# A change to a kernel

A Trainium2 kernel in raw Bass. Each change is traced through the code before it is run; then its result is given, and at the end why.

## The inputs

From the reference program:

~~~python
D_MODEL = 1024
BATCH = 1
SEQ = 1024
DEPTH = 1
DEC_BATCH = 1
DEC_SEQ = 1024
PAST_LEN = 128
HEAD_DIM = 64
HEADS_PER_GROUP = 4
ATTN_PATTERNS = ((128, 1), (512, 4), (2048, 16))
N_ATTN_HEADS = HEADS_PER_GROUP * len(ATTN_PATTERNS)
ATTN_WIDTH = N_ATTN_HEADS * HEAD_DIM
ATTN_OUT_WIDTH = HEADS_PER_GROUP * HEAD_DIM
ROPE_DIM = HEAD_DIM // 4
ROPE_THETA = 500000.0
POOL_WINDOWS = (2, 4, 8, 16)
POOL_WIDTH = D_MODEL // 2
POOL_GROUP = POOL_WIDTH // len(POOL_WINDOWS)
IN_WIDTH = POOL_WIDTH + 3 * ATTN_WIDTH
D_FF = -(-8 * D_MODEL // (3 * 256)) * 256
BLOCK_Q = 64
NORM_EPS = 1e-6
kernel_name = "gated_pool_dilated_attn_encoder"
_drawn_inputs = setup_inputs
def setup_inputs(seed: int = 0) -> dict:
    key = jax.random.key(seed)
    ks = jax.random.split(key, 18)
    f32 = jnp.float32
    def dense(k, shape, fan_in):
        return jax.random.normal(k, shape, f32) * (fan_in ** -0.5)
    def gain(k, shape):
        return 1.0 + 0.05 * jax.random.normal(k, shape, f32)
    return {
        "x_prompt": jax.random.normal(ks[0], (BATCH, SEQ, D_MODEL), f32),
        "x_sample": jax.random.normal(ks[1], (DEC_BATCH, DEC_SEQ, D_MODEL), f32),
        "norm_mix": gain(ks[2], (DEPTH, D_MODEL)),
        "w_in": dense(ks[3], (DEPTH, D_MODEL, IN_WIDTH), D_MODEL),
        "pool_maps": dense(ks[4], (DEPTH, len(POOL_WINDOWS), POOL_GROUP, POOL_GROUP), POOL_GROUP),
        "pool_scale": gain(ks[5], (DEPTH, POOL_WIDTH)),
        "w_up_pool": dense(ks[6], (DEPTH, POOL_WIDTH, D_MODEL), POOL_WIDTH),
        "w_up_attn": dense(ks[7], (DEPTH, ATTN_OUT_WIDTH, D_MODEL), ATTN_OUT_WIDTH),
        "w_gate": dense(ks[8], (DEPTH, D_MODEL, 2 * D_MODEL), D_MODEL),
        "b_gate": 0.02 * jax.random.normal(ks[9], (DEPTH, 2 * D_MODEL), f32),
        "w_out": dense(ks[10], (DEPTH, D_MODEL, D_MODEL), D_MODEL),
        "norm_ffn": gain(ks[11], (DEPTH, D_MODEL)),
        "w_ffn_gate": dense(ks[12], (DEPTH, D_MODEL, D_FF), D_MODEL),
        "w_ffn_up": dense(ks[13], (DEPTH, D_MODEL, D_FF), D_MODEL),
        "w_ffn_down": dense(ks[14], (DEPTH, D_FF, D_MODEL), D_FF),
        "norm_final": gain(ks[15], (D_MODEL,)),
    }
def setup_inputs(seed=0):
    import zlib
    import numpy as np
    out = dict(_drawn_inputs(seed))
    spreads = {}
    factors = {'b_gate': 8.0}
    for name, (base, spread) in spreads.items():
        noise = np.random.default_rng([zlib.crc32(name.encode()), seed]).standard_normal(out[name].shape)
        drawn = base * np.exp(spread * noise) if base else spread * noise
        out[name] = __import__('jax').numpy.asarray(drawn.astype(out[name].dtype))
    for name, factor in factors.items():
        out[name] = (out[name] * factor).astype(out[name].dtype)
    return out
~~~

## The kernel

This version passes the check below. Parts that the changes do not touch are left out, as marked.

~~~python
from contextlib import ExitStack
import numpy as np
import concourse.bass as bass
from concourse import mybir
F32 = mybir.dt.float32
F32R = mybir.dt.float32r
ALU = mybir.AluOpType
ACT = mybir.ActivationFunctionType
AX_X = mybir.AxisListType.X
P = 128
SEQS, T, D = 2, 1024, 1024
KD = D // P
TT = T // P
H2 = 512
HEAD, HPG, GROUPS = 64, 4, 3
# ... lines 16 to 42 left out
DOWN = (("A11", 0, True, ((0, 0),)), ("S1", 1, True, ((1, 1),)), ("S2", 0, False, ((0, 1),)),
        ("S4", 1, False, ((0, 1),)), ("S3", 0, False, ((1, 0), (1, 1))), ("A12", 1, True, ((0, 0),)),
        ("A22", 0, True, ((1, 0),)))
OUT_ADDS = 2 * TT
ADDED_BY = [OUT_ADDS + 4 * sum(len(p[3]) for p in DOWN[:o]) for o in range(len(DOWN) + 1)]
# ... lines 48 to 51 left out
FINAL = ((4, 6, 0, 2, 5, 7, 1, 3), (0, 2, 4, 6, 1, 3, 5, 7))
# ... lines 53 to 115 left out
IN_FRONT = 9
FIRST_PARTS = ([(part, p) for p in range(4) for part in ("A11", "A12")]
               + [("S2", 0), ("A22", 0), ("S2", 1), ("S2", 3), ("S2", 2)] + [("S1", p) for p in range(4)]
               + [("S3", p) for p in (0, 1, 3, 2)] + [("A22", p) for p in (1, 2, 3)] + [("S4", p) for p in range(4)])
FIRST_BANKS = (0, 1, 6, 2, 3, 4, 5, 7, 1, 2, 3, 4, 5, 7, 2, 3, 4, 7, 5, 4, 2, 7, 5, 4, 7, 5, 4, 7)
PARTS_AT = (FIRST_PARTS, [(part, p) for p in range(4) for part in TR_ORDER])
PART_AT = [{key: f for f, key in enumerate(parts)} for parts in PARTS_AT]
TILES_AT = [{key: n for n, key in enumerate(keys)} for keys in ([(p, e) for e in range(2) for p in range(4)],
                                                              [(p, e) for p in range(4) for e in range(2)])]
def place(s, m):
    return m if s or m >= len(OPENING) else PLACE[m]
def placed(s, k):
    return k if s or k >= len(OPENING) else OPENING[k]
def mix_count(s, part, p):
    c = ("S1", "S2", "S3", "S4").index(part)
    if s:
        return 4 * p + c + 1
    return (2 * p + 1, 2 * p + 2, 7 + p, 10 + p)[c]
def tr_bank(s, n):
    return TR_BANK[n] if s else FIRST_BANKS[n]
EARLY = {1: (0,)}
# ... lines 137 to 142 stand in the diff
LEAD = 3
def slot_of(s, m):
    if m < FRONT:
        return (2, 3, 1, 0)[place(s, m) % RING]
    return RING if m == FRONT else (1, 0, 2, 3)[(m - FRONT - 1) % RING]
PER_SEQ = {
    "ssx_ready": 8, "stdx_ready": 8, "ss_ready": 16, "std_ready": 16, "xn_ready": 16, "mix_made": 11, "tr_full": 28, "shi_ready": 28, "s_ready": 28,
    "fill_full": 16, "a21_ready": 5, "sum_made": 20, "hi2_ready": 31, "pure_ready": 21, "low_ready": 10,
    "t_made": PAIR_SUMS + 4 * KC, "thi_ready": N_OPS, "t_ready": N_OPS, "prod_done": N_OPS,
    "p1_copied": N_PAIRS, "sums_done": 5 * N_PAIRS,
    "rope_read": 24, "qk_ready": 24, "c11_copied": N_VP + N_SPILL, "vt_full": 12, "vst_ready": 12,
    "s_full": N_DUOS, "masked": 2 * N_DUOS, "far_zero": 4, "negmax_ready": N_DUOS, "p_ready": N_DUOS, "pt_full": N_DUOS,
    "pt_ready": N_DUOS, "o_full": N_QUADS, "o_ready": N_QUADS,
    "pooled_ready": 8, "mix_hi_ready": 4,
    "mixed_ready": 4, "diff_ready": 1, "weight_ready": 1, "coef_ready": 1, "coef_hi": 1, "coef_split": 1, "sel_ready": 1, "cT_zero": 1, "cT_full": 1, "cT_ready": 1,
    "ct_full": 12, "ct_read": 12, "two_merged": 4, "merged": 2,
    "mhi_ready": 2, "mT_ready": 2,
    "wu_hi_ready": 2 * TT, "wu_ready": 2 * TT, "up_full": 4 * TT, "sig_ready": 2 * TT, "a_read": 2 * TT, "b_read": 2 * TT,
    "y_sum": TT, "yhi_ready": TT, "y_ready": TT, "wo_hi_ready": N_WO, "wo_ready": N_WO, "wo_used": 21,
    "out_full": OUT_ADDS, "x_added": OUT_ADDS + 32,
    "silu_done": 2 * FF_PAIRS, "ff_done": 2 * FF_PAIRS, "ff_mixed": 2 * FF_PAIRS,
    "dhi_ready": 7 * KC, "d_ready": 7 * KC, "down_full": 21, "fin_ready": TT,
# ... lines 165 to 170 left out
DMA_SEMS.update({f"tiles_stored{q}": 2 for q in range(4)})
# ... lines 172 to 182 left out
def due(name, s, n):
    step = 16 if name in DMA_SEMS else 1
    return (s * PER_SEQ[name] + n) * step
# ... lines 186 to 209 left out
class Chain:
    def __init__(self, eng, sem):
        self.eng, self.sem, self.n = eng, sem, 0
    def link(self, ins):
        self.n += 1
        ins.then_inc(self.sem, 1)
        self.eng.wait_ge(self.sem, self.n)
def encoder(nc, x, w_in, maps, w_up_pool, w_up_attn, w_gate, w_out, w_fg, w_fu, w_fd,
# ... lines 218 to 220 left out
    with ctx:
        def sem(name):
            return ctx.enter_context(nc.semaphore(name))
# ... lines 224 to 228 left out
        XR = 4 * SP_
        WR = XR + 32768
# ... lines 231 to 233 left out
        X = at("X", XR, [TT, D])
# ... lines 235 to 237 left out
        xb = [[[at(f"xb{s}_{p}_{e}", o, [D]) for e, o in enumerate(os)] for p, os in enumerate(xb_at[s])] for s in range(SEQS)]
# ... lines 239 to 242 left out
        mixed1 = [[[at(f"mixed1_{s}_{p}_{c}", o, [4, P]) for c, o in enumerate(os)] for p, os in enumerate(mixed_at[s])]
                  for s in range(SEQS)]
        gain1 = [at(f"gain1_{s}", (EX + 8192, S3_ + 24576)[s], [D]) for s in range(SEQS)]
        squares1 = [at(f"squares1_{s}", (XR + 4096, S3_ + 20480)[s], [D]) for s in range(SEQS)]
# ... lines 247 to 269 left out
        upp = [at(f"upp{r}", WX + 4096 * r, [D]) for r in range(2)]
        folded = at("folded", WX + 8192, [D])
# ... lines 272 to 285 left out
        Y = at("Y", 0, [4, 7, D], F32R)
        wo_raw = [at(f"wo_raw{r}", o, [D]) for r, o in enumerate((WX, WX + 4096, EX + 4096))]
        wo_at = (WX + 8192, WR + 24576, WR + 8192)
        wo_hi = [at(f"wo_hi{r}", o, [D], F32R) for r, o in enumerate(wo_at)]
        wo_lo = [at(f"wo_lo{r}", o + 4096, [D], F32R) for r, o in enumerate(wo_at)]
        xn2 = [at(f"xn2_{p}", WR + 16384 * (1 - p % 2), [2, D]) for p in range(4)]
# ... lines 292 to 296 left out
        gain2, squares2 = at("gain2", SR, [D]), at("squares2", S3_, [D])
        squares2_last = at("squares2_last", WR + 4096, [D])
        act_f = [at(f"act_f{r}", WR + 8192 * r, [2, 2, H2]) for r in range(2)]
        comb = [at(f"comb{c}", WR + 32768 + 2048 * c, [H2]) for c in range(2)]
        r_at = [[S2_, S2_ + 2048, WX + 16384, WX + 18432, SR, SR + 2048, SR + 4096] + [WR + 2048 * n for n in range(4)],
                [4096 + 2048 * k for k in range(KC)], [4096 + 22528 + 2048 * k for k in range(KC)]]
        R = [[at(f"R{r}_{k}", o, [H2]) for k, o in enumerate(r_at[r])] for r in range(3)]
        d_raw = [at(f"d_raw{r}", WX + 2048 * r, [H2]) for r in range(4)]
        d_at = (WR + 8192, WR + 12288, WX + 8192, WX + 12288)
        d_hi = [at(f"d_hi{r}", o, [H2], F32R) for r, o in enumerate(d_at)]
        d_lo = [at(f"d_lo{r}", o + 2048, [H2], F32R) for r, o in enumerate(d_at)]
        g_fin, squares3 = at("g_fin", WR + 32768, [D]), at("squares3", S3_ + 16384, [D])
        g_odd, squares4 = at("g_odd", WR, [D]), at("squares4", WR + 4096, [D])
        off = [SR + 6144]
        def small(name, shape):
            n = int(np.prod(shape)) * 4
            o = off[0]
            off[0] = o + (n + 31) // 32 * 32
            return at(name, o, shape)
        ident_sb = small("ident_sb", [P])
        p_scale, b_g, edge_sb = small("p_scale", [4]), small("b_g", [16]), small("edge_sb", [4, 16])
# ... lines 318 to 326 stand in the diff
        upp_in = [sem(f"upp_in{r}") for r in range(2)]
        sems = {name: sem(name) for name in PER_SEQ}
        (ssx_ready, stdx_ready, ss_ready, std_ready, xn_ready, mix_made, tr_full, shi_ready, s_ready,
         fill_full, a21_ready, sum_made, hi2_ready, pure_ready, low_ready, t_made, thi_ready, t_ready, prod_done,
         p1_copied, sums_done, rope_read, qk_ready, vt_full, vst_ready, s_full, masked, far_zero,
         negmax_ready, p_ready, pt_full, pt_ready, o_full, o_ready, pooled_ready,
         mix_hi_ready, mixed_ready, diff_ready, weight_ready, coef_ready, coef_hi, coef_split, sel_ready, cT_zero, cT_full,
         cT_ready, ct_full, ct_read, two_merged, merged, mhi_ready,
         mT_ready, wu_hi_ready, wu_ready, up_full, sig_ready, a_read, b_read, y_sum, yhi_ready, y_ready, wo_hi_ready,
         wo_ready, wo_used, out_full, x_added, silu_done, ff_done, ff_mixed, dhi_ready, d_ready, down_full, fin_ready,
         wraw_half, tab_in, godd_in, mask_in, gmix_in, gffn_in, gfin_in, uh_in, mix_stored, xr_in, st_in) = (
            sems[name] for name in PER_SEQ if not name[-1].isdigit() and name != "c11_copied")
        c11_copied = sems["c11_copied"]
        (wraw_in, qk_stored, qa_in, va_in, gst_stored, ot_in, o_stored, st_stored, wu_in, gl_in, ff_stored, a12_stored) = (
            [sems[f"{name}{r}"] for r in range(2)] for name in (
                "wraw_in", "qk_stored", "qa_in", "va_in", "gst_stored", "ot_in", "o_stored", "st_stored", "wu_in", "gl_in",
                "ff_stored", "a12_stored"))
        wo_in = [sems[f"wo_in{r}"] for r in range(3)]
        xl_in, xh_in, tiles_stored, ml_in, r_in, d_in = (
            [sems[f"{name}{r}"] for r in range(4)]
            for name in ("xl_in", "xh_in", "tiles_stored", "ml_in", "r_in", "d_in"))
# ... lines 348 to 362 left out
        def parts_of(xs):
            return [a[:, c * H2:(c + 1) * H2].rearrange("p (k c) -> p k c", c=P) for a in xs for c in range(2)]
        def natural(a, g):
            return a.rearrange("p (i r) -> p r i", r=DIL[g])
        def by_residue(p, h):
            return oT[p].rearrange("p (r i) -> p r i", r=DIL[p // 2])[:, :, half(h, DIL[p // 2])]
        def half(h, parts=1):
            return slice(h * H2 // parts, (h + 1) * H2 // parts)
        def quarter_at(p, part, j):
            if p:
                i = QUARTERS.index(part)
                return ps[:, 4 + i, :].rearrange("p (k c) -> p k c", c=P), slice(0, 4), FILLS.index((p, i)) + 1
            c = 256 * (part[2] == "2")
            b = 7 if part[1] == "2" else 6
            return (ps[:, b, c:c + 256].rearrange("p (k c) -> p k c", c=P), slice(2 * j, 2 * j + 2),
                    2 * j + (1 if b == 7 else 2))
        x_t = x.rearrange("s (t p) d -> s t p d", p=P)
        out_t = out.rearrange("s (t p) d -> s t p d", p=P)
        block = ctx.enter_context(nc.Block())
        @block.sync
        def _(sp):
# ... lines 384 to 389 left out
            def pair_columns(n):
# ... lines 391 to 398 left out
                if n < FF0:
                    j = n - SPILL0 - 2
                    return (w_gate_c, P * j), (w_gate_c, D + P * j)
# ... lines 402 to 409 left out
            def store_out(s, n):
                sp.wait_ge(fin_ready, due("fin_ready", s, n + 1))
                sp.dma_start(out_t[s, FINAL[s][n]], X[:, FINAL[s][n], :]).then_inc(tiles_stored[n // 2], 16)
# ... lines 413 to 429 left out
            def last_tokens(s):
                if s:
# ... lines 432 to 437 left out
                    sp.wait_ge(tiles_stored[0], due("tiles_stored0", s, 0))
# ... lines 439 to 452 left out
            def store_v(s, g, c):
                h, j = RESULTS[c]
                sp.wait_ge(vst_ready, due("vst_ready", s, 4 * g + c + 1))
                sp.dma_start(v_rows[g, half(h), P * j:P * j + P].rearrange("(b p) c -> p b c", p=P), vst[c][:, :, :]
                             ).then_inc(v_stored[g], 16)
            def store_spill(s, n, c):
# ... lines 459 to 463 left out
                sp.dma_start(sp_rows[2 * (n - SPILL0) + j][:, half(h)], gst[c % 2][:, :]).then_inc(gst_stored[c % 2], 16)
# ... lines 465 to 472 left out
            def load_v(s, p):
                g, c = p // 2, slice(P * (p % 2), P * (p % 2 + 1))
# ... lines 475 to 501 left out
            def load_channels(s, e):
# ... lines 503 to 510 left out
                dst, src = (Uh[:, 8:8 + H2 + 8], slice(0, H2 + 8)) if h == 0 else (Uh[:, 0:8 + H2], slice(H2 - 8, T))
                sp.dma_start(dst, sp_rows[g][:, src]).then_inc(uh_in, 16)
            def store_mix(s, e):
                g, h = POOL_JOBS[e]
                sp.wait_ge(pooled_ready, due("pooled_ready", s, e + 1))
                sp.dma_start(mix_rows[g][:, half(h)], Uh[:, 8:8 + H2]).then_inc(mix_stored, 16)
# ... lines 517 to 538 left out
            def load_up(s, j):
# ... lines 540 to 543 left out
                c = slice(P * j, P * j + P)
# ... lines 545 to 558 left out
            def store_part(i, part, src, stored):
                sp.dma_start(d_rows[PARTS.index(part), i], src).then_inc(stored, 16)
# ... lines 561 to 575 left out
            def load_rows(s, m):
# ... lines 577 to 592 left out
                sp.dma_start(R[r][k][:, :], w_fd_r[c * KC + k][:, half(j)]).then_inc(r_in[q % 4], 16)
            def load_part(s, m):
# ... lines 595 to 598 left out
                sp.dma_start(d_raw[r][:, :], d_rows[PARTS.index(DOWN[o][0]), k]).then_inc(d_in[r], 16)
            for s in range(SEQS):
# ... lines 601 to 606 left out
                for m in range(FRONT):
# ... lines 608 to 613 left out
                    if o == 0 and (1 if s else 2) <= n < FF0 - 1:
                        sp.wait_ge(t_ready, due("t_ready", s, place(s, 7 * n - 1) + 1))
                        if s and n == 1:
                            sp.wait_ge(fin_ready, due("fin_ready", s, 0))
# ... lines 618 to 624 left out
                    if n >= SPILL0 and o in (3, 5, 6):
                        store_spill(s, n, (3, 5, 6).index(o))
# ... lines 627 to 686 left out
                for op in range(4, N_WO):
                    if op < 8:
                        for t in (2 * op - 8, 2 * op - 7):
                            sp.dma_start(X[:, t, :], x_t[s, t]).then_inc(xr_in, 16)
                    load_out(s, op)
                for h in range(2):
                    sp.wait_ge(wo_ready, due("wo_ready", s, N_WO - 2 + h))
                    for j, (w, c) in enumerate(pair_columns(FF0)):
                        rows = slice(4 * h, 4 * h + 4)
                        sp.dma_start(wraw_of(s, FF0)[:, rows, j, :], w[:, rows, c:c + P]
                                     ).then_inc(wraw_in[FF0 % 2] if h else wraw_half, 16)
                sp.wait_ge(x_added, due("x_added", s, OUT_ADDS))
# ... lines 699 to 701 left out
                    for n in (FF0 + 2 * i + 2, FF0 + 2 * i + 3):
                        sp.wait_ge(t_ready, due("t_ready", s, 7 * (n - 1)))
                        load_pair(s, n)
                    store_diagonal(s, i)
                    store_a12(s, i)
                    store_sums(s, i)
                sp.wait_ge(ff_stored[0], due("ff_stored0", s, 30))
                sp.wait_ge(ff_stored[1], due("ff_stored1", s, 30))
                for m in range(N_PROD, N_OPS):
                    load_rows(s, m)
                    load_part(s, m)
                    if m == N_PROD + 3:
                        store_diagonal(s, steps - 1)
                    if m == N_PROD + 4:
                        store_a12(s, steps - 1)
                    if m == N_PROD + 5:
                        store_sums(s, steps - 1, range(2))
                    if m == N_PROD + 6:
                        store_sums(s, steps - 1, range(2, 4))
                    if m == N_PROD + 3 * KC and s + 1 < SEQS:
# ... lines 722 to 729 stand in the diff
                return parts_of([xb[s][p][0], xb[s][p][1]]), [a[:, :, :] for a in mixed1[s][p]]
            def mix_s1(s, p):
                (_, _, a21, a22), (s1, _, _, _) = quarters_and_sums(s, p)
                pool.wait_ge(xn_ready, due("xn_ready", s, TILES_AT[s][p, 1] + 1))
                if s and p == 2:
                    pool.wait_ge(tr_full, due("tr_full", s, 7))
                nc.gpsimd.tensor_tensor(s1, a21, a22, ALU.add).then_inc(mix_made, 1)
            def mix_s2(s, p):
                (a11, _, _, _), (s1, s2, _, _) = quarters_and_sums(s, p)
                pool.wait_ge(mix_made, due("mix_made", s, mix_count(s, "S1", p)))
                nc.gpsimd.tensor_tensor(s2, s1, a11, ALU.subtract).then_inc(mix_made, 1)
            def mix_s3(s, p):
                (a11, _, a21, _), (_, _, s3, _) = quarters_and_sums(s, p)
                nc.gpsimd.tensor_tensor(s3, a11, a21, ALU.subtract).then_inc(mix_made, 1)
            def mix_s4(s, p):
                (_, a12, _, _), (_, s2, _, s4) = quarters_and_sums(s, p)
                pool.wait_ge(mix_made, due("mix_made", s, mix_count(s, "S2", p)))
                nc.gpsimd.tensor_tensor(s4, a12, s2, ALU.subtract).then_inc(mix_made, 1)
            def sum_low(s, p, parts=SUM_PARTS):
                for part in parts:
                    n = PARTS.index(part)
                    pool.wait_ge(hi2_ready, due("hi2_ready", s, HI2[part, p][-1]))
                    nc.gpsimd.tensor_tensor(S[:, p, n, 1, :, :], mixed2[p][MADE.index(part)][:, :, :],
# ... lines 753 to 774 left out
            def merge_sum(s, q, h):
                i = 2 * q + h
                pool.wait_ge(ct_read, due("ct_read", s, 3 * i + 2))
                total = natural(mT[q][:, half(h)], 1)
# ... lines 779 to 855 left out
            def up_low(s, j):
# ... lines 857 to 859 left out
                for a, rows in enumerate((slice(0, 4), slice(4, 6))):
# ... lines 861 to 870 left out
            for s in range(SEQS):
# ... lines 872 to 925 left out
                for m in range(N_PROD, N_OPS):
                    o, k = divmod(m - N_PROD, KC)
                    low_part(s, m, rows_of(o, k))
                    for i in range(len(SUMS_AT) if s + 1 < SEQS else 0):
# ... lines 930 to 937 left out
        def _(pe):
# ... lines 939 to 948 left out
            def part_transposes(s, fs):
                made = {"S1": 1, "S2": 2, "S3": 3, "S4": 4}
                for f in fs:
# ... lines 952 to 955 left out
                    src = {"A11": low[:, 0:H2], "A12": low[:, H2:D], "A22": high[:, H2:D]}
# ... lines 957 to 998 left out
            def scores(s, duo):
                first = PAIR_BANKS[duo % 2]
                for unit in (2 * duo, 2 * duo + 1):
# ... lines 1002 to 1008 left out
                    for h in range(2):
                        if unit % 2 == 0:
                            bank_read(first + h)
                        rows = slice(HEAD * h, HEAD * h + HEAD)
# ... lines 1013 to 1032 left out
            def prob_v(s, q):
# ... lines 1034 to 1038 left out
                for duo in (2 * q, 2 * q + 1):
                    pT, c0 = probT[duo % 2], 2 * P * (duo % 2)
                    for us in ((slice(0, 2),) if g == 1 else (slice(0, 1), slice(1, 2))):
                        tiles = window(g, (2 * duo + us.start) % TT)[2]
                        for c, v in enumerate(tiles):
                            length = v_tokens(g)[v][1]
                            for h in range(2):
                                rows = slice(HEAD * h, HEAD * h + HEAD)
# ... lines 1047 to 1071 left out
            def fold_maps(g):
# ... lines 1073 to 1078 left out
                for h in range(2):
                    ins = nc.tensor.matmul(ps[:, 6 + h, :], mapsT[:, g, :], upp[g % 2][:, half(h)], start=True, stop=True)
# ... lines 1081 to 1090 left out
            def spread_coefficients(s, f):
# ... lines 1092 to 1097 left out
                nc.tensor.matmul(ps[:, b, :], sel[:, 2 * g + q, :, :].rearrange("r h e -> r (h e)"), coefT[:, half(h)],
# ... lines 1099 to 1194 left out
            def up_products(s, j, a):
# ... lines 1196 to 1198 left out
                for h in range(2):
# ... lines 1200 to 1203 left out
                    for k, hl in enumerate(rows):
# ... lines 1205 to 1207 left out
                        ins = three(ps[:, b, :], w, [x[:, half(h)] for x in hl], k == 0, k == len(rows) - 1)
                    ins.then_inc(up_full, 1)
                    last[b] = (("a_read", "b_read")[a], s, 2 * j + h + 1)
            def out_products(s, visit, tiles):
# ... lines 1212 to 1217 left out
                for t in tiles:
                    for n in range(2):
                        b = 2 * OUT_ROUNDS[rnd][0].index(t) + n
# ... lines 1221 to 1223 left out
                        ins = three(ps[:, b, :], w, [a[r][:, half(n)] for a in (wo_hi, wo_lo)], v == 0, v == 7)
                        if v == 7:
                            ins.then_inc(out_full, 1)
                            last[b] = ("x_added", s, 2 * t + n + 1)
                if v < 7 and t == OUT_ROUNDS[rnd][0][-1]:
                    ins.then_inc(wo_used, 1)
            def down_products(s, m, ts=range(4)):
# ... lines 1231 to 1235 left out
                for t in ts:
# ... lines 1237 to 1245 left out
                    if k == KC - 1:
                        last[b] = ("x_added", s, ADDED_BY[o + 1] - 4 + t + 1)
            for s in range(SEQS):
# ... lines 1249 to 1282 left out
                for m in range(N_PROD, N_OPS if s + 1 < SEQS else N_OPS - TAIL):
                    down_products(s, m)
                    o, k = divmod(m - N_PROD, KC)
                    if o == 6 and s + 1 < SEQS:
                        part_transposes(s + 1, EARLY.get(k, ()))
                if s + 1 == SEQS:
# ... lines 1289 to 1292 left out
        def _(act):
# ... lines 1294 to 1297 left out
            nc.scalar.activation(root[:, :], eps[:, :], ACT.Sqrt)
            def blocks(a):
                return a.rearrange("p (k c) -> p k c", c=P)
            def stats(s, n, t, x_now, squares):
                nc.scalar.activation(squares[:, :], x_now, ACT.Square, accum_out=ss[:, t:t + 1]).then_inc(ss_ready, 1)
                act.wait_ge(ss_ready, due("ss_ready", s, n))
                nc.scalar.activation(std[:, t:t + 1], ss[:, t:t + 1], ACT.Sqrt,
                                     bias=eps[:, :], scale=1.0 / D).then_inc(std_ready, 1)
            def first_stats(s, p, es=range(2)):
                for e in es:
                    act.wait_ge((xl_in, xh_in)[e][p], due(f"x{'lh'[e]}_in{p}", s, 1))
                    t, n = slice(2 * p + e, 2 * p + e + 1), TILES_AT[s][p, e] + 1
                    nc.scalar.activation(squares1[s][:, :], xb[s][p][e][:, :], ACT.Square, accum_out=ssx[:, t]
                                         ).then_inc(ssx_ready, 1)
                    act.wait_ge(ssx_ready, due("ssx_ready", s, n))
                    nc.scalar.activation(stdx[:, t], ssx[:, t], ACT.Sqrt, bias=eps[:, :], scale=1.0 / D
                                         ).then_inc(stdx_ready, 1)
            def second_stats(s, t):
                act.wait_ge(x_added, due("x_added", s, 2 * t + 2))
                if t == 7:
                    act.wait_ge(fill_full, due("fill_full", s, 8))
                stats(s, t + 1, t, X[:, t, :], squares2 if t < 7 else squares2_last)
            def part_his(s, fs):
                for f in fs:
# ... lines 1322 to 1326 left out
                    nc.scalar.copy(S[:, p, PARTS.index(part), 0, :, :], blocks(ps[:, tr_bank(s, f), :])
                                   ).then_inc(shi_ready, 1)
            def quarter_his(s, p, j=0, parts=PURE):
                for part in parts:
                    quarter, ks, n = quarter_at(p, part, j)
                    act.wait_ge(fill_full, due("fill_full", s, n))
                    nc.scalar.copy(S[:, p, PARTS.index(part), 0, ks, :], quarter).then_inc(hi2_ready, 1)
# ... lines 1334 to 1339 left out
            def sum_his(s, p, parts=SUM_PARTS):
                for part in parts:
# ... lines 1342 to 1344 left out
                    nc.scalar.copy(S[:, p, PARTS.index(part), 0, :, :], mixed2[p][MADE.index(part)][:, :, :]
# ... lines 1346 to 1403 left out
            def exp_duo(s, duo):
                act.wait_ge(negmax_ready, due("negmax_ready", s, duo + 1))
                for unit in (2 * duo, 2 * duo + 1):
                    wid, c = window(unit // UNITS, unit % TT)[1], 256 * (unit % 2)
                    for h in range(2):
                        k0 = at_key(unit // UNITS, unit % TT)
                        ins = nc.scalar.activation(prob[duo % 2][:, unit % 2, h, k0:k0 + wid],
                                                   ps[:, PAIR_BANKS[duo % 2] + h, c:c + wid], ACT.Exp,
                                                   bias=st[:, unit // TT % 2, unit % TT, h:h + 1],
                                                   scale=HEAD ** -0.5,
                                                   accum_out=st[:, unit // TT % 2, unit % TT, 2 + h:3 + h])
                ins.then_inc(p_ready, 1)
            def evict_probs(s, duo):
# ... lines 1417 to 1420 left out
                banks, pT = slice(PAIR_BANKS[duo % 2], PAIR_BANKS[duo % 2] + 2), probT[duo % 2]
# ... lines 1422 to 1439 left out
            def scale_maps():
                act.wait_ge(maps_turned, 1)
                for g in range(POOL_GROUPS):
                    ins = nc.scalar.activation(mapsT[:, g, :], ps[:, 6, g * P:(g + 1) * P], ACT.Identity,
                                               scale=p_scale[:, g:g + 1])
# ... lines 1445 to 1471 left out
            def up_hi(s, j):
# ... lines 1473 to 1476 left out
                for rows in (slice(0, 4), slice(4, 6)):
                    nc.scalar.copy(wu_hi[r][:, rows, :], wu_raw[r][:, rows, :]).then_inc(wu_hi_ready, 1)
            def sigmoid(s, j, a):
                r = j % 2
                act.wait_ge(gl_in[r], due(f"gl_in{r}", s, j // 2 + 1))
                nc.scalar.activation(gl[r][:, a, :], gl[r][:, a, :], ACT.Sigmoid,
                                     bias=b_g[:, 8 * a + j:8 * a + j + 1]).then_inc(sig_ready, 1)
# ... lines 1484 to 1505 left out
            def ff_pair(s, n):
                if n > FF0:
                    first_product(s, n)
                for o in range(7):
                    operand_hi(s, 7 * n + o + 4)
                    if n == N_PAIRS - 1 and o > 2:
                        part_hi(s, N_PROD + o - 3)
                    if (n - FF0) % 2 == 0 and o in (2, 4, 5, 6):
                        silu(s, n, (2, 4, 5, 6).index(o))
            def part_hi(s, m):
                d = m - N_PROD
                act.wait_ge(d_in[d % 4], due(f"d_in{d % 4}", s, d // 4 + 1))
                if d in (2, 3):
                    act.wait_ge(t_ready, due("t_ready", s, N_PROD))
                elif d > 3:
                    act.wait_ge(prod_done, due("prod_done", s, m - 3))
                nc.scalar.copy(d_hi[d % 4][:, :], d_raw[d % 4][:, :]).then_inc(dhi_ready, 1)
            def final_stats(s, n):
                t = FINAL[s][n]
                act.wait_ge(x_added, due("x_added", s, ADDED_BY[6] if n < 4 else ADDED_BY[6] + t // 2 + 1))
# ... lines 1526 to 1531 stand in the diff
            for s in range(SEQS):
                if s == 0:
                    for p in range(4):
                        first_stats(s, p, (0,))
                    part_his(s, range(5))
                    operand_hi(s, 0)
                    part_his(s, range(5, 7))
                    operand_hi(s, 2)
                    first_stats(s, 0, (1,))
                    part_his(s, range(7, 8))
                    first_stats(s, 1, (1,))
                    first_product(s, 0)
                    first_stats(s, 2, (1,))
                    operand_hi(s, 7)
                    first_stats(s, 3, (1,))
                    operand_hi(s, 9)
                    operand_hi(s, 1)
                    first_product(s, 1)
                    part_his(s, range(8, 11))
                    operand_hi(s, 4)
# ... lines 1552 to 1557 left out
                else:
                    operand_hi(s, 2)
                    operand_hi(s, 3)
                    final_stats(s - 1, 4)
                    first_product(s, 0)
                    final_stats(s - 1, 5)
                    store_out(s - 1, 4)
                    store_out(s - 1, 5)
                for m in range(FRONT):
# ... lines 1567 to 1589 left out
                    if s and m in (3, 4):
                        final_stats(s - 1, 3 + m)
# ... lines 1592 to 1665 left out
                quarter_his(s, 3, 0, ("A11",))
                copy_a21(s, 3)
                quarter_his(s, 3, 0, ("A22", "A12"))
                first_product(s, FF0)
                sum_his(s, 3, ("S2", "S3", "S1"))
                sum_his(s, 2, ("S4",))
                sum_his(s, 3, ("S4",))
                for n in range(FF0, N_PAIRS):
                    ff_pair(s, n)
                for m in range(N_PROD, N_OPS):
                    o, k = divmod(m - N_PROD, KC)
                    if o == 6 and s + 1 < SEQS:
                        part_his(s + 1, EARLY.get(k - 1, ()))
                    if m + 4 < N_OPS:
                        part_hi(s, m + 4)
                        operand_hi(s, m + 4)
                    if o == 2 and k == 0:
                        act.wait_ge(ff_stored[0], due("ff_stored0", s, 36))
                        act.dma_start(g_fin[:, :], norm_final.partition_broadcast(P)).then_inc(gfin_in, 16)
                    if s + 1 < SEQS and (o, k) in STATS_AT:
# ... lines 1686 to 1700 stand in the diff
            chain = Chain(dve, dve_chain)
            V_ = nc.vector
            def blocks(a):
                return a.rearrange("p (k c) -> p k c", c=P)
            def normed(s, n, t, out, src, gain, ready):
                dve.wait_ge(std_ready, due("std_ready", s, n))
                chain.link(V_.reciprocal(rstd[:, t:t + 1], std[:, t:t + 1]))
                V_.scalar_tensor_tensor(out=out, in0=src, scalar=rstd[:, t:t + 1], in1=gain[:, :],
                                        op0=ALU.mult, op1=ALU.mult).then_inc(ready, 1)
            def first_norm(s, t):
                if t == 0:
                    dve.wait_ge(gmix_in, due("gmix_in", s, 1))
                x = xb[s][t // 2][t % 2][:, :]
                dve.wait_ge(stdx_ready, due("stdx_ready", s, TILES_AT[s][t // 2, t % 2] + 1))
                chain.link(V_.reciprocal(rstdx[:, t:t + 1], stdx[:, t:t + 1]))
                V_.scalar_tensor_tensor(out=x, in0=x, scalar=rstdx[:, t:t + 1], in1=gain1[s][:, :],
                                        op0=ALU.mult, op1=ALU.mult).then_inc(xn_ready, 1)
            def last_pair():
                return parts_of(xb[0][3]), [a[:, :, :] for a in mixed1[0][3]]
            def last_pair_first():
# ... lines 1721 to 1737 left out
            def second_norm(s, t):
# ... lines 1739 to 1742 left out
                normed(s, t + 1, t, xn2[t // 2][:, t % 2, :], X[:, t, :], gain2, xn_ready)
            def part_los(s, fs):
                for f in fs:
                    part, p = PARTS_AT[s][f]
                    part = PARTS.index(part)
# ... lines 1748 to 1750 left out
            def quarter_low(s, p, part, j=0):
                quarter, ks, _ = quarter_at(p, part, j)
                n = PARTS.index(part)
# ... lines 1754 to 1778 left out
            def sum_lows(s, p, parts):
                for part in parts:
                    n = PARTS.index(part)
                    dve.wait_ge(hi2_ready, due("hi2_ready", s, HI2[part, p][-1]))
                    V_.tensor_tensor(S[:, p, n, 1, :, :], mixed2[p][MADE.index(part)][:, :, :],
# ... lines 1784 to 1821 left out
            def rope_job(s, n, c):
# ... lines 1823 to 1834 left out
                V_.tensor_tensor(r_c, ps[:, bank_of(s, n, c), :], rope_cos[:, half(h)], ALU.mult)
                V_.stream_shuffle(r_sh, ps[:, bank_of(s, n, c), :], partner).then_inc(rope_read, 1)
                dve.wait_ge(rope_read, due("rope_read", s, job + 1))
                chain.link(V_.tensor_tensor(r_s[:, :], r_sh, rope_sin[:, half(h)], ALU.mult))
                if s and n < 2 and c == 0:
                    dve.wait_ge(tiles_stored[2 + n], due(f"tiles_stored{2 + n}", s, 0))
# ... lines 1841 to 1847 left out
            def softmax_duo(s, duo):
# ... lines 1849 to 1867 left out
                V_.tensor_scalar(st[:, p % 2, qb:qb + 2, 0:2].rearrange("p u h -> p h u"), mx[:, :, :],
                                 -HEAD ** -0.5, None, ALU.mult).then_inc(negmax_ready, 1)
# ... lines 1870 to 1873 left out
            def window_sums(s, e, ks):
                g, h = POOL_JOBS[e]
                if ks[0] == 0:
                    dve.wait_ge(uh_in, due("uh_in", s, e + 1))
                    pad = slice(0, 8) if h == 0 else slice(H2 + 8, H2 + 16)
# ... lines 1879 to 1884 left out
            def window_means(s, e):
# ... lines 1886 to 1889 left out
                chain.link(V_.tensor_tensor(at_edge, at_edge, edge_sb[:, g, 8 * h:8 * h + 8], ALU.mult))
                V_.scalar_tensor_tensor(out=Uh[:, 8:8 + H2], in0=cur[:, a:a + H2], scalar=1.0 / w, in1=Uh[:, 8:8 + H2],
                                        op0=ALU.mult, op1=ALU.subtract).then_inc(pooled_ready, 1)
# ... lines 1893 to 1902 left out
            def merge_coefficients(s):
# ... lines 1904 to 1906 left out
                chain.link(V_.tensor_tensor(heads(den), heads(d3[:, 0, :]), dens[0], ALU.mult))
                for g in (1, 2):
                    chain.link(V_.tensor_tensor(heads(part), heads(d3[:, g, :]), dens[g], ALU.mult))
                    chain.link(V_.tensor_tensor(den, den, part, ALU.add))
                chain.link(V_.reciprocal(den, den))
                V_.tensor_tensor(d3[:, :, :], d3[:, :, :], den.unsqueeze(1).broadcast_to([P, 3, 32]), ALU.mult
# ... lines 1913 to 1923 left out
            def merge_step(s, f):
# ... lines 1925 to 1931 left out
                V_.tensor_tensor(natural(mT[q][:, half(h)], g) if g == 0 else o, o, natural(spread, g), ALU.mult
# ... lines 1933 to 1937 left out
                total = natural(mT[q][:, half(h)], g)
# ... lines 1939 to 1949 left out
            def gated(s, j):
                g = gl[j % 2]
                for a, read in enumerate((a_read, b_read)):
                    dve.wait_ge(sig_ready, due("sig_ready", s, 2 * j + a + 1))
                    for h in range(2):
                        dve.wait_ge(up_full, due("up_full", s, UP_COUNT[j, a, h]))
                        V_.tensor_tensor(g[:, a, half(h)], g[:, a, half(h)], ps[:, 4 * (j % 2) + 2 * a + h, :], ALU.mult
# ... lines 1957 to 1961 left out
                c = slice(j * P, (j + 1) * P)
                V_.tensor_tensor(Y[:, :, 4:7:2, c], g[:, 0, :].rearrange("p (a e c) -> p a e c", e=2, c=P),
                                 Y[:, :, 3:7:2, c].bitcast(F32), ALU.subtract).then_inc(y_ready, 1)
            def add_projected(s, *tiles):
                for t in tiles:
                    for n in range(2):
                        dve.wait_ge(out_full, due("out_full", s, 2 * t + n + 1))
                        xs = X[:, t, half(n)]
                        V_.tensor_tensor(xs, xs, ps[:, 2 * (t % 3) + n, :], ALU.add).then_inc(x_added, 1)
# ... lines 1971 to 1976 left out
            def times(s, n, c):
# ... lines 1978 to 1985 left out
                V_.tensor_tensor(a, a, ps[:, bank0(n) + c, :], ALU.mult).then_inc(ff_done, 1)
# ... lines 1987 to 2006 left out
                    a, b, c = r2, r3, r2
                else:
                    dve.wait_ge(thi_ready, due("thi_ready", s, N_PROD + 5 * KC + k + 1))
                    dve.wait_ge(t_ready, due("t_ready", s, N_PROD + 2 * KC + k + 1))
                    a, b, c = r1, r3, r1
                V_.tensor_tensor(a, b, c, ALU.subtract).then_inc(t_made, 1)
            def add_quarter(s, o, which, ts=range(4)):
                _, group, _, quarters = DOWN[o]
                h, n = quarters[which]
                for t in ts:
                    if t == 3:
                        dve.wait_ge(prod_done, due("prod_done", s, N_PROD + KC * (o + 1)))
                    else:
                        dve.wait_ge(down_full, due("down_full", s, 3 * o + t + 1))
                    if o == 3:
                        dve.wait_ge(x_added, due("x_added", s, ADDED_BY[2] + t + 1))
                    xs = X[:, 2 * t + h, half(n)]
                    V_.tensor_tensor(xs, xs, ps[:, 4 * group + t, :], ALU.add).then_inc(x_added, 1)
            def final_norm(s, n):
                t = FINAL[s][n]
# ... lines 2027 to 2032 stand in the diff
                        first_norm(s, 2 * p)
                    part_los(s, range(6))
                    first_norm(s, 1)
                    part_los(s, range(6, 8))
                    for p in range(1, 4):
                        first_norm(s, 2 * p + 1)
                    last_pair_first()
                    part_los(s, range(8, 11))
                    last_pair_third()
                    part_los(s, range(11, 14))
                    last_pair_fourth()
                    part_los(s, range(14, 17))
                    after_product(s, 1)
                    third_pair_fourth()
                    part_los(s, range(17, 24))
                    after_product(s, 3)
                    after_product(s, 4)
                    part_los(s, range(24, 27))
                    rope_job(s, 0, 0)
                    part_los(s, range(27, 28))
                dve.wait_ge(const_in, 16 * 3)
                for m in range(FRONT + 1):
# ... lines 2055 to 2062 left out
                    if m and n < N_QK and o in (2, 4, 5, 6) and not (s == 0 and done in (2, 9)):
                        rope_job(s, n, (2, 4, 5, 6).index(o))
                    if s and m in (5, 6):
                        final_norm(s - 1, 1 + m)
# ... lines 2067 to 2136 left out
                for n in range(FF0, N_PAIRS):
                    for o in range(7):
                        after_product(s, 7 * n + o)
                        if n == N_PAIRS - 1 and o > 2:
                            part_low(s, N_PROD + o - 3)
                        if (n - FF0) % 2 and o in (2, 4, 5, 6):
                            times(s, n, (2, 4, 5, 6).index(o))
                for m in range(N_PROD, N_OPS):
                    o, k = divmod(m - N_PROD, KC)
                    if k == 0 and o:
                        add_quarter(s, o - 1, 0)
                    if k == 1 and o == 5:
                        add_quarter(s, o - 1, 1)
                    if o == 6 and s + 1 < SEQS:
                        part_los(s + 1, EARLY.get(k - 1, ()))
                    if m + 4 < N_OPS:
                        part_low(s, m + 4)
                    o_soon, k_soon = divmod(m + 5 - N_PROD, KC)
                    if o_soon in (1, 2, 4):
                        rows_sum(s, o_soon, k_soon)
                    if o == 5:
                        rows_sum(s, 5, k)
                    if o == 6 and k == 2:
                        dve.wait_ge(gfin_in, due("gfin_in", s, 1))
                    if s + 1 < SEQS and (o, k) in NORMS_AT:
# ... lines 2162 to 2167 stand in the diff
                    final_norm(s, 4)
                    final_norm(s, 5)
# ... lines 2170 to 2176 stand in the diff
    inv = (THETA ** (-np.arange(ROPE_HALF, dtype=np.float32) / ROPE_HALF)).astype(np.float32)
    ang = np.arange(T, dtype=np.float32)[:, None] * inv[None, :]
    cos, sin = np.cos(ang.astype(np.float64)).T, np.sin(ang.astype(np.float64)).T
    rope = np.zeros((P, 2, T), np.float32)
    rope[:, 0] = 1.0
    for h in range(2):
        a, b = HEAD * h, HEAD * h + ROPE_HALF
        rope[a:b, 0], rope[b:b + ROPE_HALF, 0] = cos, cos
        rope[a:b, 1], rope[b:b + ROPE_HALF, 1] = -sin, sin
    q, k = np.arange(P)[:, None], np.arange(256)[None, :]
    masks = np.stack([np.where(np.abs(k - o - q) <= RADIUS, 0.0, -BIG) for o in (64, 0)], 1)
    kk = np.arange(P)[None, :]
    diag = np.where(q % 2 == kk % 2, 0.0, -BIG)
    edge = np.ones((P, POOL_GROUPS, 16), np.float32)
    for g in range(POOL_GROUPS):
        w = 2 << g
        for c in range(16):
            i = c if c < 8 else T - 16 + c
            edge[:, g, c] = w / (min(i + w // 2, T) - max(i - w // 2, 0))
    return rope, masks.astype(np.float32), diag.astype(np.float32), np.eye(P, dtype=np.float32), edge
WEIGHTS = ("w_in", "pool_maps", "w_up_pool", "w_up_attn", "w_gate", "w_out", "w_ffn_gate", "w_ffn_up",
           "w_ffn_down", "norm_mix", "norm_ffn", "norm_final", "pool_scale", "b_gate")
COLUMNS = ("pool_scale", "b_gate")
def kernel(**inputs):
# ... lines 2201 to 2218 left out
    up_rows = nc.dram_tensor("up_rows", (P, POOL_GROUPS, D), F32, kind="Internal").ap()
    d_rows = nc.dram_tensor("d_rows", (7, KC, P, H2), F32, kind="Internal").ap()
    out = nc.dram_tensor("out", (SEQS, T, D), F32, kind="ExternalOutput").ap()
# ... lines 2222 to 2225 left out
~~~

## The check

Each version is built for the chip and then run in the instruction-level simulator with its race detector on. The run must end, and the outputs must be finite and agree with the reference within bounds. A version can fail by a data race, a semaphore race, a deadlock, NaN or inf, wrong values, a read of memory that it has not written, or a refusal by the build. The simulator fills memory that was never written with NaN and refuses most reads of bytes that still belong to an earlier tile.

## Change 1, to the kernel above

~~~diff
--- before.py
+++ after.py
@@ -137,6 +137,7 @@
 EARLY.update({k: tuple(range(3 * k - 5, 3 * k - 2)) for k in range(2, KC)})
 STATS_AT = ((2, 10), (3, 2), (3, 6), (3, 9))
 FINAL_AT = ((5, 6, 7, 8), (2, 3, 6, 7))
+REST_AT = (4, 5, 8, 9)
 NORMS_AT = ((3, 0), (3, 1), (3, 4), (3, 6), (4, 4), (4, 8), (6, 3), (6, 4))
 SUMS_AT = ((4, 1), (4, 4), (4, 7), (4, 10), (6, 4), (6, 5), (6, 6), (6, 7), (6, 8), (6, 8), (6, 9), (6, 10))
 TAIL = 3
@@ -318,9 +319,11 @@
         eps, root = small("eps", [1]), small("root", [1])
         ss, std, rstd, mx = small("ss", [TT]), small("std", [TT]), small("rstd", [TT]), small("mx", [2, 2])
         ssx, stdx, rstdx = small("ssx", [TT]), small("stdx", [TT]), small("rstdx", [TT])
+        rest_ss, rest = small("rest_ss", [4]), small("rest", [4])
         mn, wden, d3 = small("mn", [32]), small("wden", [32]), small("d3", [3, 32])
         assert off[0] <= EX and base + EX + 14336 <= nc.sbuf_usable_end
         ps = ctx.enter_context(nc.psum_tensor("ps", [P, 8, H2], F32))
+        rest_by_act, rest_by_dve, rest_stored = (sem(n) for n in ("rest_by_act", "rest_by_dve", "rest_stored"))
         eps_set, const_in, dve_chain, maps_in, maps_turned, mapsT_ready, folded_full, folded_ready, folded_stored, last_made, ident_in = (
             sem(n) for n in ("eps_set", "const_in", "dve_chain", "maps_in", "maps_turned", "mapsT_ready", "folded_full",
                              "folded_ready", "folded_stored", "last_made", "ident_in"))
@@ -722,8 +725,15 @@
                         sp.wait_ge(prod_done, due("prod_done", s, N_PROD))
                         first_tokens(s + 1)
                 if s + 1 == SEQS:
-                    for n in range(TT):
+                    for n in range(4):
                         store_out(s, n)
+                    for n in range(4, TT):
+                        t = FINAL[s][n]
+                        sp.wait_ge(fin_ready, due("fin_ready", s, n + 1))
+                        sp.dma_start(out_t[s, t][:, half(0)], X[:, t, half(0)]).then_inc(tiles_stored[n // 2], 16)
+                        if n < TT - 1:
+                            sp.wait_ge(rest_by_act, 8 + n - 3)
+                            sp.dma_start(out_t[s, t][:, half(1)], X[:, t, half(1)]).then_inc(rest_stored, 16)
         @block.gpsimd
         def _(pool):
             def quarters_and_sums(s, p):
@@ -1526,6 +1536,28 @@
                 if n == 4 and s + 1 < SEQS:
                     act.wait_ge(t_ready, due("t_ready", s + 1, 0))
                 stats(s, TT + n + 1, t, X[:, t, :], squares3 if n < 4 else squares4)
+            def rest_stats(n):
+                t, i = FINAL[SEQS - 1][n], slice(n - 4, n - 3)
+                act.wait_ge(x_added, due("x_added", SEQS - 1, ADDED_BY[5]))
+                nc.scalar.activation(squares3[:, half(1)], X[:, t, half(1)], ACT.Square, accum_out=rest_ss[:, i]
+                                     ).then_inc(rest_by_act, 1)
+                act.wait_ge(rest_by_act, 2 * (n - 4) + 1)
+                nc.scalar.activation(rest[:, i], rest_ss[:, i], ACT.Identity, bias=eps[:, :], scale=1.0 / D
+                                     ).then_inc(rest_by_act, 1)
+            def closing_stats(n):
+                s, t, i = SEQS - 1, FINAL[SEQS - 1][n], slice(n - 4, n - 3)
+                act.wait_ge(x_added, due("x_added", s, ADDED_BY[6] + t // 2 + 1))
+                nc.scalar.activation(squares4[:, half(0)], X[:, t, half(0)], ACT.Square, accum_out=ss[:, t:t + 1]
+                                     ).then_inc(ss_ready, 1)
+                act.wait_ge(ss_ready, due("ss_ready", s, TT + n + 1))
+                act.wait_ge(rest_by_act, 2 * (n - 3))
+                nc.scalar.activation(std[:, t:t + 1], ss[:, t:t + 1], ACT.Sqrt, bias=rest[:, i], scale=1.0 / D
+                                     ).then_inc(std_ready, 1)
+            def norm_rest(n):
+                t = FINAL[SEQS - 1][n]
+                act.wait_ge(rest_by_dve, 4 + n - 3)
+                xs = X[:, t, half(1)]
+                nc.scalar.activation(xs, xs, ACT.Copy, scale=rstd[:, t:t + 1]).then_inc(rest_by_act, 1)
             def store_out(s, n):
                 act.wait_ge(fin_ready, due("fin_ready", s, n + 1))
                 act.dma_start(out_t[s, FINAL[s][n]], X[:, FINAL[s][n], :]).then_inc(tiles_stored[n // 2], 16)
@@ -1686,15 +1718,22 @@
                         first_stats(s + 1, STATS_AT.index((o, k)))
                     if o == 6 and k in FINAL_AT[s]:
                         final_stats(s, FINAL_AT[s].index(k))
+                    if s + 1 == SEQS and o == 6 and k in REST_AT:
+                        rest_stats(4 + REST_AT.index(k))
                     if o == 6 and k > 8 and s + 1 < SEQS:
                         operand_hi(s + 1, k - 9)
                 if s + 1 < SEQS:
                     part_his(s + 1, EARLY[KC - 1])
                 else:
                     for n in range(4, TT):
-                        final_stats(s, n)
+                        closing_stats(n)
+                        norm_rest(n)
+                    t = FINAL[s][TT - 1]
+                    act.wait_ge(rest_by_act, 12)
+                    act.dma_start(out_t[s, t][:, half(1)], X[:, t, half(1)]).then_inc(rest_stored, 16)
             for q in range(4):
                 act.wait_ge(tiles_stored[q], due(f"tiles_stored{q}", SEQS, 0))
+            act.wait_ge(rest_stored, 16 * 4)
         @block.vector
         def _(dve):
             nc.vector.memset(eps[:, :], EPS).then_inc(eps_set, 1)
@@ -2027,6 +2066,18 @@
                 if n == 4 and s + 1 < SEQS:
                     dve.wait_ge(godd_in, due("godd_in", s, 1))
                 normed(s, TT + n + 1, t, X[:, t, :], X[:, t, :], g_fin if n < 4 or s + 1 == SEQS else g_odd, fin_ready)
+            def scale_rest(n):
+                xs = X[:, FINAL[SEQS - 1][n], half(1)]
+                dve.wait_ge(rest_by_act, 2 * (n - 4) + 1)
+                V_.tensor_tensor(xs, xs, g_fin[:, half(1)], ALU.mult).then_inc(rest_by_dve, 1)
+            def closing_norm(n):
+                s, t = SEQS - 1, FINAL[SEQS - 1][n]
+                xs = X[:, t, half(0)]
+                dve.wait_ge(std_ready, due("std_ready", s, TT + n + 1))
+                V_.reciprocal(rstd[:, t:t + 1], std[:, t:t + 1]).then_inc(rest_by_dve, 1)
+                dve.wait_ge(rest_by_dve, 4 + n - 3)
+                V_.scalar_tensor_tensor(out=xs, in0=xs, scalar=rstd[:, t:t + 1], in1=g_fin[:, half(0)],
+                                        op0=ALU.mult, op1=ALU.mult).then_inc(fin_ready, 1)
             for s in range(SEQS):
                 if s == 0:
                     for p in range(4):
@@ -2162,6 +2213,8 @@
                         first_norm(s + 1, NORMS_AT.index((o, k)))
                     if o == 6 and k - 2 + s in FINAL_AT[s]:
                         final_norm(s, FINAL_AT[s].index(k - 2 + s))
+                    if s + 1 == SEQS and o == 6 and k - 1 in REST_AT:
+                        scale_rest(4 + REST_AT.index(k - 1))
                 if s + 1 < SEQS:
                     add_quarter(s, 6, 0)
                     part_los(s + 1, EARLY[KC - 1])
@@ -2170,7 +2223,7 @@
                 else:
                     add_quarter(s, 6, 0, (0, 1))
                     for t in range(4):
-                        final_norm(s, 4 + t)
+                        closing_norm(4 + t)
                         if t < 2:
                             add_quarter(s, 6, 0, (t + 2,))
 def constants():
~~~

### Trace

1. Hunks in order.
 - Constant `REST_AT = (4, 5, 8, 9)`.
 - Small tiles `rest_ss`, `rest`, each [4].
 - Semaphores `rest_by_act`, `rest_by_dve`, `rest_stored`.
 - SP tail: tiles 0 to 3 stored whole, tiles 4 to 7 by halves.
 - ACT: `rest_stats`, `closing_stats`, `norm_rest`, called in o == 6 and after the loop; one ACT store and a final wait.
 - DVE: `scale_rest`, `closing_norm`, with their calls. Besides these, the buffers are X, squares3, squares4, ss, std, rstd, eps and g_fin. No PSUM bank is newly touched.

2. Space and semaphores. Each new small tile takes 32 bytes. From SR + 6144 the printed allocations are 512 + 32 + 64 + 256, then 64, 128, 96, the new 64, then 128 + 128 + 384 = 1856 bytes, ending at SR + 8000. EX is set in left-out lines, so the assert cannot be decided here; a region bound on an 8192-byte step would hold it. The semaphores number 152, and three more make 155 of the 256 on the core, of which some are reserved.

3. Is half 1 of the odd tiles final when `rest_stats` reads it? FINAL[1][4:] = 1, 3, 5, 7. `add_quarter` writes `X[:, 2 * t + h, half(n)]`. Odd tiles' half 1 is quarter (1,1), in S1 (o = 1) and S3 (o = 4). A12 is (0,0) and A22 is (1,0). ADDED_BY[5] = 16 + 4·6 = 40. The second S3 quarter is added at o = 5, k = 1 and brings the count to 40. ADDED_BY[6] = 44 and the total is 48, the PER_SEQ value. A wait for 48 + 40 therefore covers every write to these bytes by the adds.

4. Can squares3 at S3_ + 16384 be written at that time? `final_stats` 0 and 1 run earlier on ACT at k = 2 and 3, after ADDED_BY[6], with the same buffer. The first `rest_stats` is at k = 4. The PSUM page of the Trainium skill states that the ACT queue is strict FIFO, so the weaker new wait opens no earlier window. Scratch rewrites occur on ACT as before, and nobody reads the scratch.

5. Counts of `rest_by_act`. n = 4: Square gives 1, ACT waits 1, Identity gives 2. n = 5: wait 3, then 4. n = 7: wait 7, then 8. `norm_rest` brings 9, 10, 11, 12. SP waits 8 + n - 3 = 9, 10, 11 for n = 4, 5, 6, and ACT waits 12. Only ACT increments it, in queue order, so each value names one instruction. Each added stage reading a fresh ACT result has a completion wait: rest_ss by 2(n-4)+1, rest by 2(n-3), ss by ss_ready.

6. Counts of `rest_by_dve`. `scale_rest` runs where k - 1 is in REST_AT, at k = 5, 6, 9, 10, giving 1 to 4. Reciprocals give 5 to 8. DVE waits 5, 6, 7, 8 before using rstd, which covers the same-engine read that the Trainium skill's VectorE page warns about. `norm_rest` waits on the same values; a value of 5 includes all four `scale_rest` writes and rstd of the tile.

7. Does `scale_rest` overwrite X while ACT still squares it? It waits 2(n-4)+1, which is the completed Square of that tile. Its g_fin operand was waited for through `gfin_in` at o = 6, k = 2, before k = 5. Closed.

8. Does the order of loops allow a cycle? DVE at k = 5 waits on ACT at k = 4. ACT at k = 4 first runs `part_hi(m + 4)`, needing prod_done of m + 1, thus the product of k = 4. Its low half came from DVE at k = 0, because `part_low(s, m + 4)` precedes. The last trip has DVE k = 10 waiting for ACT k = 9, where the m + 4 branch ends past N_OPS. The fourth stats add no wait on another engine beyond x_added 40. No cycle appears.

9. Closing loop by hand. DVE adds t = 0, 1 (45, 46). ACT closing 4 has tile 1 and waits 44 + 0 + 1 = 45; std goes out. DVE reciprocal gives rest_by_dve 5, then the scaled half 0 gives fin_ready; DVE adds t = 2 (47). ACT `norm_rest(4)` needs only 5. Closing 5, tile 3, waits 46. Closing 6, tile 5, waits 47, which DVE adds after closing 4. Closing 7 waits 48, added after closing 5. DVE never waits on `norm_rest`, so it moves forward.

10. squares4 half 0 lies at WR + 4096, over an R0 row. Was its old wait dropped? `closing_stats` keeps ADDED_BY[6] + t // 2 + 1, exactly the removed call's wait, and writes only half the bytes. ss_ready and std_ready increments remain one per tile, with the same numbers TT + n + 1.

11. Values. rest = ss_rest / D + eps, then std = sqrt(ss_half0 / D + rest), the root of the full mean plus eps once. Half 1 becomes x·g·rstd, and half 0 x·rstd·g. `Identity` with a [P,1] bias and `Copy` with a [P,1] scale are affine forms the ScalarE page of the Trainium skill describes; the Copy takes no bias operand. That page does not say whether the builder limits Copy.

12. Stores. Half 0 follows fin_ready n + 1; half 1 of n = 4, 5, 6 follows `rest_by_act`, n = 7 is on ACT after 12. tiles_stored still takes two DMAs per q per sequence: n = 4, 5 in 2 and n = 6, 7 in 3, so the last wait of 64 holds. rest_stored gets four increments of 16 from two queues, but is waited for only at the full 64, so no partial sum can pass. Each tile's halves are disjoint in X and out.

13. The riskiest new access is ACT's in-place scaling of X half 1 after DVE's in-place multiply; `act.wait_ge(rest_by_dve, 4 + n - 3)` orders it. Remaining doubts are the unseen EX bound and the builder's view of Copy with a tensor scale. The forecast is a pass.

Verdict before the run: it passes the check (chance of passing: 90 in 100).

### Result

The version passed the check. It also gave the right result on a Trainium2 chip.

## Why change 1 passed

A near version read memory that it had not written, or went out of bounds:

~~~text
RuntimeError: Attempt to read data for sbuf tensor R0_10_249 (id: 206) accessed memory that's potentially conflicting with
  - squares4_287 (line 227, 
~~~

From that version to this one:

~~~diff
--- before.py
+++ after.py
@@ -1540,5 +1540,5 @@
                 t, i = FINAL[SEQS - 1][n], slice(n - 4, n - 3)
                 act.wait_ge(x_added, due("x_added", SEQS - 1, ADDED_BY[5]))
-                nc.scalar.activation(squares4[:, half(1)], X[:, t, half(1)], ACT.Square, accum_out=rest_ss[:, i]
+                nc.scalar.activation(squares3[:, half(1)], X[:, t, half(1)], ACT.Square, accum_out=rest_ss[:, i]
                                      ).then_inc(rest_by_act, 1)
                 act.wait_ge(rest_by_act, 2 * (n - 4) + 1)
~~~

The easiest place to break was the scratch output of `rest_stats`, which runs at k = 4, 5, 8 and 9 of `o == 6`, while the down products are still in progress. Its wait is only `x_added` at `ADDED_BY[5]`, 88 for sequence 1. `nc.scalar.activation(squares3[:, half(1)], ...` keeps it right: on the same ACT queue `final_stats` 0 and 1 have already written all of squares3 at k = 2 and 3, behind the later count `ADDED_BY[6]`, 92.

The near version differs only in writing `squares4[:, half(1)]`. By `at("squares4", WR + 4096, [D])` that half is WR + 6144 to WR + 8192. The last entry of `r_at[0]` puts R0_10 at WR + 6144 with 2048 bytes, exactly the same range. The message names these two tensors. The reader is likely the preparation of row 10 for the last product; ACT's `operand_hi(s, m + 4)` reaches that row only at k = 6, two trips after the first scratch write.

`closing_stats` may still use squares4: it takes half 0, the bytes of R0_9, after the loop and behind `ADDED_BY[6] + t // 2 + 1`. The deciding overlap comes from the code's addresses, and the message confirms it.

The trace in hindsight. The forecast was right. Step 4 decided it: the new squares3 write stands behind `final_stats` 0 and 1, whose wait is 48 + 44 = 92, against 88 for the new one. Step 10 gives the matching reason for squares4.

Recounted: 1856 bytes and SR + 8000; 16 + 4·6 = 40; 1 to 12 on `rest_by_act`; 1 to 8 on `rest_by_dve`; 64 on each `tiles_stored` and on `rest_stored`.

Step 2 rested on left-out lines for EX; the build settles the assert. Steps 11 and 13 left open whether Copy takes a [P,1] scale; the build and the right result settle that too. Step 13 named the in-place scaling of X as the riskiest access, while the near version broke at the scratch of step 4.

To carry over. When statistics are moved ahead of the last products behind a weaker wait, compute the byte range of their discarded scratch output and check that no operand row still to be read lies there.
